# A change to a kernel

A Trainium2 kernel in raw Bass. Each change is traced through the code before it is run; then its result is given, and at the end why.

## The inputs

From the reference program:

~~~python
D_MODEL = 1024
BATCH = 1
SEQ = 256
DEPTH = 2
CHUNK = 64
N_MIXERS = 2
LRU_WIDTH = D_MODEL
LRU_BLOCKS = 8
LRU_BLOCK = LRU_WIDTH // LRU_BLOCKS
CONV_WIDTH = 4
LRU_C = 8.0
FOX_HEADS = 16
FOX_HEAD_DIM = D_MODEL // FOX_HEADS
Q_BLOCK = 2 * CHUNK
D_FF = 7 * D_MODEL // 2
N_EXPERTS = 8
TOP_K = 2
RMS_EPS = 1e-6
N_LRU = (DEPTH + 1) // 2
N_FOX = DEPTH // 2
N_DENSE = (DEPTH + 1) // 2
N_MOE = DEPTH // 2
kernel_name = "hybrid_rglru_fox_moe_trunk"
_drawn_inputs = setup_inputs
def setup_inputs(seed: int = 0) -> dict:
    key = jax.random.key(seed)
    ks = jax.random.split(key, 24)
    f32 = jnp.float32
    nrm = lambda k, shape, s: jax.random.normal(k, shape, f32) * s
    D = D_MODEL
    u = jax.random.uniform(ks[8], (N_LRU, LRU_WIDTH), f32, minval=0.9, maxval=0.999)
    a0 = u ** (1.0 / LRU_C)
    log_lambda = jnp.log(a0) - jnp.log1p(-a0)
    return {
        "x": nrm(ks[0], (BATCH, SEQ, D), 1.0),
        "norm_mix": 1.0 + nrm(ks[1], (DEPTH, D), 0.01),
        "norm_ffn": 1.0 + nrm(ks[2], (DEPTH, D), 0.01),
        "lru_w_in": nrm(ks[3], (N_LRU, D, 2 * LRU_WIDTH), D ** -0.5),
        "lru_conv_w": nrm(ks[4], (N_LRU, CONV_WIDTH, LRU_WIDTH), CONV_WIDTH ** -0.5),
        "lru_conv_b": nrm(ks[5], (N_LRU, LRU_WIDTH), 0.01),
        "lru_w_a": nrm(ks[6], (N_LRU, LRU_BLOCKS, LRU_BLOCK, LRU_BLOCK), LRU_BLOCK ** -0.5),
        "lru_b_a": nrm(ks[7], (N_LRU, LRU_WIDTH), 0.01),
        "lru_w_x": nrm(ks[9], (N_LRU, LRU_BLOCKS, LRU_BLOCK, LRU_BLOCK), LRU_BLOCK ** -0.5),
        "lru_b_x": nrm(ks[10], (N_LRU, LRU_WIDTH), 0.01),
        "lru_log_lambda": log_lambda,
        "lru_w_out": nrm(ks[11], (N_LRU, LRU_WIDTH, D), LRU_WIDTH ** -0.5),
        "fox_w_in": nrm(ks[12], (N_FOX, D, 4 * D + FOX_HEADS), D ** -0.5),
        "fox_b_f": jax.random.uniform(ks[13], (N_FOX, FOX_HEADS), f32, minval=1.0, maxval=6.0),
        "fox_q_gain": 1.0 + nrm(ks[14], (N_FOX, FOX_HEAD_DIM), 0.01),
        "fox_k_gain": 1.0 + nrm(ks[15], (N_FOX, FOX_HEAD_DIM), 0.01),
        "fox_w_out": nrm(ks[16], (N_FOX, D, D), D ** -0.5),
        "ffn_w_gate": nrm(ks[17], (N_DENSE, D, D_FF), D ** -0.5),
        "ffn_w_up": nrm(ks[18], (N_DENSE, D, D_FF), D ** -0.5),
        "ffn_w_down": nrm(ks[19], (N_DENSE, D_FF, D), D_FF ** -0.5),
        "moe_router": nrm(ks[20], (N_MOE, D, N_EXPERTS), D ** -0.5),
        "moe_w_gate": nrm(ks[21], (N_MOE, N_EXPERTS, D, D_FF), D ** -0.5),
        "moe_w_up": nrm(ks[22], (N_MOE, N_EXPERTS, D, D_FF), D ** -0.5),
        "moe_w_down": nrm(ks[23], (N_MOE, N_EXPERTS, D_FF, D), D_FF ** -0.5),
    }
def setup_inputs(seed=0):
    import zlib
    import numpy as np
    out = dict(_drawn_inputs(seed))
    spreads = {}
    factors = {'lru_b_a': 8.0, 'lru_b_x': 4.031, 'fox_q_gain': 4.012, 'fox_k_gain': 4.042}
    for name, (base, spread) in spreads.items():
        noise = np.random.default_rng([zlib.crc32(name.encode()), seed]).standard_normal(out[name].shape)
        drawn = base * np.exp(spread * noise) if base else spread * noise
        out[name] = __import__('jax').numpy.asarray(drawn.astype(out[name].dtype))
    for name, factor in factors.items():
        out[name] = (out[name] * factor).astype(out[name].dtype)
    return out
~~~

## The kernel

This version passes the check below. Parts that the changes do not touch are left out, as marked.

~~~python
from contextlib import ExitStack
import concourse.bass as bass
from concourse import mybir
P = 128
D = 1024
KT = D // P
T = 256
TT = T // P
F = 3584
CW = 512
UK = 4
FC = F // CW
H = 16
HD = D // H
# ... lines 15 to 22 left out
RR = 6
FFN_UNITS = FC * 6
# ... lines 25 to 44 left out
def group_table(jobs):
    units, place = [], {}
# ... lines 47 to 66 left out
def at(count, per, i):
    return count if i is None else i * per + count
class Group:
    def __init__(self, kinds, first, groups, i=None):
        self.kinds, self.jobs, self.i, self.m0, self.g0 = kinds, len(kinds), i, first, groups
        self.table, self.place = TABLES[kinds]
    def units(self, n):
        return at(self.m0 + n, 2 * FFN_UNITS, self.i)
# ... lines 75 to 82 left out
    def landed(self, pos):
# ... lines 84 to 90 left out
    return EARLY.index(m) if group in (None, FIRST_H) and m in EARLY else None
# ... lines 92 to 96 left out
def hybrid_trunk(nc, x, norm_mix, norm_ffn, lru_w_in, lru_conv_w, lru_conv_b, lru_w_a, lru_b_a, lru_w_x, lru_b_x,
                 lru_log_lambda, lru_w_out, fox_w_in, fox_b_f, fox_q_gain, fox_k_gain, fox_w_out, ffn_w_gate,
                 ffn_w_up, ffn_w_down, moe_router, moe_w_gate, moe_w_up, moe_w_down, out):
    with ExitStack() as ctx:
        def sem(name):
            return ctx.enter_context(nc.semaphore(name))
        def sb(name, shape, dt=F32, where=None):
            return (where or ctx).enter_context(nc.sbuf_tensor(name, shape, dt))
        ps = ctx.enter_context(nc.psum_tensor("ps", [P, 8, CW], F32))
        raw = sb("raw", [P, RR, UK * CW])
        whi = sb("whi", [P, HR, UK * CW], F32R)
        wlo = sb("wlo", [P, LR, UK * CW], F32R)
        X = sb("X", [P, TT, D])
        with ExitStack() as r3:
            rows3 = sb("rows3", [P, 3 * D], where=r3)
        with ExitStack() as l3:
            yl_hi, yl_lo = (sb(s, [P, D], F32R, where=l3) for s in ("yl_hi", "yl_lo"))
            xl = sb("xl", [P, KT, P], F32R, where=l3)
        sb("rows3_home", [P, 3 * D])
        xn = rows3[:, 0:TT * D].rearrange("p (t d) -> p t d", t=TT)
        junk = rows3[:, TT * D:]
        hT_hi = sb("hT_hi", [P, KT, T], F32R)
        hT_lo = sb("hT_lo", [P, KT, T], F32R)
        ident = sb("ident", [P, P])
# ... lines 121 to 123 left out
        mask = sb("mask", [P, T])
        mask_r = sb("mask_r", [P, T], F32R)
# ... lines 126 to 128 left out
        par = sb("par", [P, 96])
# ... lines 130 to 134 left out
        rstd = sb("rstd", [P, 8])
        mhalf = sb("mhalf", [P, H])
        PAR_CONVW, PAR_CONVB, PAR_BA, PAR_BX, PAR_LAM, PAR_MIX, PAR_FFN = 0, 32, 40, 48, 56, 64, 80
        GAIN = [PAR_MIX, PAR_FFN, PAR_MIX + KT, PAR_FFN + KT]
        wf = sb("wf", [P, KT, H])
        wf2 = sb("wf2", [P, KT, 2 * H], F32R)
# ... lines 141 to 143 left out
        nFT = sb("nFT", [P, T], F32R)
# ... lines 145 to 148 left out
        rw = sb("rw", [P, KT, E])
        rw2 = sb("rw2", [P, KT, 2 * E], F32R)
# ... lines 151 to 154 left out
        with ExitStack() as a1:
            xpad = sb("xpad", [P, KT, CONV - 1 + T], where=a1)
            xc = sb("xc", [P, KT, T], where=a1)
            rg = sb("rg", [P, KT, T], where=a1)
            gi = sb("gi", [P, KT, T], where=a1)
            av = sb("av", [P, KT, T], where=a1)
# ... lines 161 to 166 stand in the diff
            fT_lo = sb("fT_lo", [P, 2, 4, T], F32R, where=a2)
        with ExitStack() as a3:
            oT_hi = sb("oT_hi", [P, KT, T], F32R, where=a3)
            oT_lo = sb("oT_lo", [P, KT, T], F32R, where=a3)
            qT = sb("qT", [P, KT, T], where=a3)
            kT = sb("kT", [P, KT, T], where=a3)
# ... lines 173 to 175 left out
        with ExitStack() as a4:
# ... lines 177 to 190 left out
            S = sb("S", [P, TT, 2 * P], F32R, where=a4)
            ST = sb("ST", [P, 2, T], F32R, where=a4)
# ... lines 193 to 206 left out
        qf = xpad[:, :, 0:T]
# ... lines 208 to 216 left out
        LEFT, RIGHT = range(UK), range(UK, KT)
        T_BANK = {"H": (2, 2), "HL": (0, 4)}
        landed = [sem(f"landed{i}") for i in range(RR)]
        hi_done = sem("hi_done")
        lo_done = sem("lo_done")
        used = sem("used")
        x_in, par_in, wax_in, small_in, gb_in = (sem(s) for s in ("x_in", "par_in", "wax_in", "small_in", "gb_in"))
        consts, pow_done, gx_done = sem("consts"), sem("pow_done"), sem("gx_done")
        par_T, xn_T, gate_r, gate_i, f_mm, f_cum, f_T, qk_T, scored, probs_T, pv_done, o_T, routed, slotted = (
            sem(s) for s in ("par_T", "xn_T", "gate_r", "gate_i", "f_mm", "f_cum", "f_T", "qk_T", "scored",
                             "probs_T", "pv_done", "o_T", "routed", "slotted"))
        sumsq, h_hi, lam_exp, small_hi, xp_in, gelu, sig_r, sig_i, a_exp, th_done, mult_done, z_hi = (
            sem(s) for s in ("sumsq", "h_hi", "lam_exp", "small_hi", "xp_in", "gelu", "sig_r", "sig_i", "a_exp",
                             "th_done", "mult_done", "z_hi"))
        f_silu, f_ahi, squared, f_exp, fT_hi_done, qk_done, v_done, g_sig, exped, pT_done, o_hi, w_exp, hn_hi_done = (
            sem(s) for s in ("f_silu", "f_ahi", "squared", "f_exp", "fT_hi_done", "qk_done", "v_done", "g_sig",
                             "exped", "pT_done", "o_hi", "w_exp", "hn_hi_done"))
        chain, par_done, ms_done, xn_done, h_lo, conv_done, lam_neg, lam_done, small_lo, m2_done, z_done, z_lo = (
            sem(s) for s in ("chain", "par_done", "ms_done", "xn_done", "h_lo", "conv_done", "lam_neg", "lam_done",
                             "small_lo", "m2_done", "z_done", "z_lo"))
        x_done, f_act, f_alo, f_neg, f_log, f_negF, fT_lo_done, ssq_done, qn_done, nmax = (
            sem(s) for s in ("x_done", "f_act", "f_alo", "f_neg", "f_log", "f_negF", "fT_lo_done", "ssq_done",
                             "qn_done", "nmax"))
        o_done, o_lo, hn_done, hn_lo_done, picked, w_diff, blocks, zeros, edges, qkg_done, const_r = (
            sem(s) for s in ("o_done", "o_lo", "hn_done", "hn_lo_done", "picked", "w_diff", "blocks",
                             "zeros", "edges", "qkg_done", "const_r"))
        m_T, m_TS, m_gat = (sem(s) for s in ("m_T", "m_TS", "m_gat"))
        m_scat = [sem(f"m_scat{j}") for j in range(2)]
        m_yhi, m_silu, m_thi, m_ST, m_xh = (sem(s) for s in ("m_yhi", "m_silu", "m_thi", "m_ST", "m_xh"))
        m_ylo, m_acc, m_act, m_tlo, m_S, m_xl, m_col, m_fin = (
            sem(s) for s in ("m_ylo", "m_acc", "m_act", "m_tlo", "m_S", "m_xl", "m_col", "m_fin"))
        l_gcopy, l_gsum, l_silu, l_ucopy, l_usum, l_act, l_T, l_thi, l_tlo = (
# ... lines 249 to 254 stand in the diff
        def swiglu_units(gate, up, dn):
            def d(c):
                return [(dn, c * UK, j) for j in range(2)]
            for c in range(FC):
# ... lines 259 to 286 left out
        block = ctx.enter_context(nc.Block())
        @block.sync
        def _(sp):
            for t in range(TT):
                sp.dma_start(X[:, t], x[0, t * P:(t + 1) * P, :]).then_inc(x_in, 16)
# ... lines 292 to 299 stand in the diff
                    sp.dma_start(wax[:, 0], lru_w_a[0].rearrange("h i j -> i h j")).then_inc(wax_in, 16)
                    sp.dma_start(wax[:, 1], lru_w_x[0].rearrange("h i j -> i h j")).then_inc(wax_in, 16)
            def expert_load(group, i, experts):
                job, matrix, row, col, width = group.table[i]
                tiles = UK * CW // width
                src = expert_w[matrix][bass.ds(experts[job], 1), row * P:(row + tiles) * P, col:col + width].rearrange(
                    "o (k p) n -> p (o k) n", p=P)
                m = group.m0 + i
                n = early_at(m, group)
                if n is not None:
# ... lines 310 to 316 stand in the diff
                expert_load(FIRST_H, i, (0,))
            sp.wait_ge(probs_T, 12)
            expert_load(FIRST_H, EARLY[0] - N_MOE, (0,))
            for i in (5, 6):
                expert_load(FIRST_H, i, (0,))
            sp.wait_ge(o_T, 4)
            expert_load(FIRST_H, EARLY[1] - N_MOE, (0,))
            for i in range(7, FFN_UNITS):
                if N_MOE + i not in EARLY:
                    expert_load(FIRST_H, i, (0,))
            def expert_at(col):
                return sp.value_load(ids[0:1, col], min_val=0, max_val=E - 1)
            sp.wait_ge(blocks, 1)
            second = expert_at(slice(2, 3))
            for i in range(FFN_UNITS):
                expert_load(SECOND_H, i, (second,))
            loops = sp.value_load(nblk_i[0:1, 0:1], min_val=LOOPS, max_val=LOOPS_MAX)
            def pair_loads(n):
                experts = tuple(expert_at(bass.ds(n * 2 + 4 + job, 1)) for job in range(2))
                for i in range(2 * FFN_UNITS):
                    expert_load(Group("HL", PAIRS_M, 2, n), i, experts)
            pair_loads(0)
            with sp.Fori(1, loops) as n:
                pair_loads(n)
            pair_loads(loops)
            for n in range(4):
                j, t = n // 2, n % 2
                sp.wait_ge(m_fin, n + 1)
                sp.dma_start(out[0, t * P:(t + 1) * P, j * CW:(j + 1) * CW], X[:, t, j * CW:(j + 1) * CW]
                             ).then_inc(out_done, 16)
            sp.wait_ge(out_done, 64)
        @block.gpsimd
        def _(pool):
            pool.memset(ident[:], 0.0).then_inc(consts, 1)
# ... lines 351 to 357 left out
            pool.affine_select(out=ident[:], in_=ident[:], compare_op=ALU.not_equal, fill=1.0, base=0,
# ... lines 359 to 361 left out
            pool.affine_select(out=mask[:, P:T], in_=mask[:, P:T], compare_op=ALU.is_ge, fill=NEG, base=0,
                               pattern=[[-1, P]], channel_multiplier=1).then_inc(consts, 1)
            pool.memset(nFT[:].bitcast(F32), 0.0).then_inc(consts, 1)
            def rms_pow(r):
                pool.wait_ge(ms_done, r + 1)
                pool.tensor_tensor(rstd[:, 2 * r:2 * r + 2], ms[:, 2 * r:2 * r + 2], mhalf[:, 0:2],
                                   ALU.pow).then_inc(pow_done, 1)
# ... lines 369 to 373 left out
            for half in range(2):
                for i, g in enumerate((fox_q_gain, fox_k_gain)):
# ... lines 376 to 383 left out
            for cc in range(4):
                pool.wait_ge(ssq_done, 2 * cc + 2)
                pool.tensor_tensor(ssq[:, 2], ssq[:, 1], mhalf[:], ALU.pow).then_inc(pow_done, 1)
                pool.wait_ge(pow_done, 3 + 2 * cc + 1)
                pool.tensor_tensor(ssq[:, 2].rearrange("p (t h) -> p t h", t=TT),
                                   ssq[:, 2].rearrange("p (t h) -> p t h", t=TT),
                                   rstd[:, 4:6].unsqueeze(2).to_broadcast([P, TT, 8]), ALU.mult).then_inc(pow_done, 1)
            pool.wait_ge(o_T, 4)
            pool.dma_start(gb[:], norm_ffn[1].partition_broadcast(P)).then_inc(gb_in, 16)
            pool.wait_ge(x_done, 6)
            pool.memset(tab[:], 0.0).then_inc(zeros, 1)
            pool.memset(ST[:, 1].bitcast(F32), 0.0).then_inc(zeros, 1)
            pool.memset(weight[:], 0.0).then_inc(zeros, 1)
# ... lines 397 to 403 stand in the diff
                while first + nxt[0] <= min(first + n, last):
                    m = first + nxt[0]
                    n_early = early_at(m, group)
                    if n_early is not None:
                        src = early[n_early]
                        act.wait_ge(early_in[n_early], 16)
                    else:
                        pos = raw_place(m, group)[0]
                        src = raw[:, pos % RR]
                        act.wait_ge(landed[pos % RR], (group or FIRST_H).landed(pos))
                    if m >= HR:
                        act.wait_ge(used, (group or FIRST_H).units(m - HR + 1 - (group or FIRST_H).m0))
                    nc.scalar.activation(whi[:, m % HR], src, ACT.Copy).then_inc(hi_done, 1)
                    nxt[0] += 1
            def squares(r):
                nc.scalar.activation(junk[:], X[:, 0, :], ACT.Square, accum_out=ss[:, 2 * r:2 * r + 1]
                                     ).then_inc(sumsq, 1)
            def stream_squares(r, half):
                for t in range(TT):
                    act.wait_ge(x_done, 2 * r - 1 + half)
                    act.wait_ge(sumsq, 4 * r - 3 + 2 * half + t)
                    nc.scalar.activation(junk[:, 0:CW], X[:, t, half * CW:(half + 1) * CW], ACT.Square,
                                         accum_out=ssh[:, r % 2, half, t:t + 1]).then_inc(sumsq, 1)
            def transposed_hi(r, ks=range(KT)):
                for k in ks:
                    act.wait_ge(xn_T, 4 * r + k // 2 + 1)
                    nc.scalar.activation(hT_hi[:, k], ps[:, T_BANK0[r] + k // 2, (k % 2) * T:(k % 2 + 1) * T], ACT.Copy,
                                         scale=par[:, GAIN[r] + k:GAIN[r] + k + 1]).then_inc(h_hi, 1)
            for load in par_loads[0:4]:
# ... lines 433 to 441 stand in the diff
            for ch in range(2):
                hi_to(2 * ch + 3)
                act.wait_ge(used, 2 * ch + 2)
                for i in range(2):
                    bank = 4 + 2 * ch + i
                    nc.scalar.activation(xpad[:, 4 * ch + 2 * i:4 * ch + 2 * i + 2, CONV - 1:],
                                         ps[:, bank].rearrange("p (c t) -> p c t", t=T), ACT.Copy).then_inc(xp_in, 1)
            for ch in range(2):
                hi_to(6 + ch)
                for ready, done, dst, par0, bank0 in ((gate_r, sig_r, rg, PAR_BA, 4), (gate_i, sig_i, gi, PAR_BX, 6)):
                    for i in range(4):
                        c = 4 * ch + i
                        act.wait_ge(ready, 2 * (c // 2) + 2)
                        nc.scalar.activation(dst[:, c], ps[:, bank0 + i // 2, (i % 2) * T:(i % 2 + 1) * T],
                                             ACT.Sigmoid, bias=par[:, par0 + c:par0 + c + 1]).then_inc(done, 1)
            act.wait_ge(lam_done, 2)
            act.wait_ge(sig_r, KT)
            for c in range(KT):
                nc.scalar.activation(av[:, c], rg[:, c], ACT.Exp, scale=lt[:, 4, c:c + 1]).then_inc(a_exp, 1)
                nc.scalar.activation(rg[:, c], rg[:, c], ACT.Tanh, scale=lt[:, 5, c:c + 1]).then_inc(th_done, 1)
# ... lines 462 to 466 left out
            for ch in range(2):
                act.wait_ge(used, 2 * ch + 6)
# ... lines 469 to 471 left out
            for g in range(2):
                act.wait_ge(z_done, g + 1)
                nc.scalar.activation(hT_hi[:, 4 * g:4 * g + 4], yb[:, 4 * g:4 * g + 4], ACT.Copy).then_inc(z_hi, 1)
# ... lines 475 to 478 left out
            nc.scalar.activation(wf2[:, :, 0:H], wf[:], ACT.Copy).then_inc(small_hi, 1)
            nc.scalar.activation(rw2[:, :, 0:E], rw[:], ACT.Copy).then_inc(small_hi, 1)
# ... lines 481 to 483 left out
            transposed_hi(1, LEFT)
            hi_to(N_FFN + 2)
            stream_squares(1, 1)
            transposed_hi(1, RIGHT)
            act.wait_ge(pow_done, 2)
            for c in range(FC):
                hi_to(N_FFN + base(c) + (4 if c else 5))
                act.wait_ge(used, N_FFN + base(c) + (2 if c else 3))
                if c:
                    act.wait_ge(ff_T, c)
                for t in range(TT):
                    nc.scalar.activation(sil[:, t], ps[:, t], ACT.Silu, scale=rstd[:, 2 + t:3 + t]).then_inc(f_silu, 1)
                hi_to(N_FFN + base(c) + 7)
                act.wait_ge(ff_T, c + 1)
                nc.scalar.activation(fT_hi[:, c % 2].rearrange("p c t -> p (c t)"),
                                     ps[:, 2:4].rearrange("p b n -> p (b n)"), ACT.Copy).then_inc(f_ahi, 1)
# ... lines 500 to 505 left out
            for cc in range(5):
# ... lines 507 to 509 left out
                act.wait_ge(used, m + 1)
# ... lines 511 to 520 left out
                if 1 <= cc <= 4:
                    q = cc - 1
                    dst = (qT if q < 2 else kT)[:, 4 * (q % 2):4 * (q % 2) + 4]
                    act.wait_ge(qk_T, q + 1)
                    act.wait_ge(qkg_done, 1)
                    nc.scalar.activation(dst.rearrange("p c t -> p (c t)"),
                                         ps[:, 2 * q:2 * q + 2].rearrange("p b n -> p (b n)"), ACT.Copy,
                                         scale=qkg[:, q // 2:q // 2 + 1]).then_inc(qk_done, 1)
                if cc == 4:
                    for t in range(TT):
                        nc.scalar.activation(V[:, t, 0:CW], ps[:, bank + t], ACT.Copy,
                                             scale=rstd[:, 4 + t:5 + t]).then_inc(v_done, 1)
                if cc == 2:
                    act.wait_ge(f_T, 1)
                    nc.scalar.activation(nFT[0:H, :], ps[0:H, 0, 0:T], ACT.Copy).then_inc(fT_hi_done, 1)
# ... lines 536 to 549 left out
            def probs_hi(*rounds):
                for r in rounds:
# ... lines 552 to 554 left out
                    nc.scalar.activation(pT[:, r % 2].rearrange("p a k -> p (a k)"),
                                         ps[:, 3 * (1 - r // 3 % 2) + r % 3], ACT.Copy).then_inc(pT_done, 1)
            def late_values_hi():
                act.wait_ge(used, N_FOX + 14)
# ... lines 559 to 561 left out
            def gate_sigmoid(half):
                act.wait_ge(used, N_FOX + 12 + 4 * half)
# ... lines 564 to 566 left out
            def outputs_T_hi(*rounds):
                for r in rounds:
                    act.wait_ge(o_T, r + 1)
                    nc.scalar.activation(oT_hi[:, 2 * r:2 * r + 2].rearrange("p k t -> p (k t)"), ps[:, O_BANKS[r]],
                                         ACT.Copy).then_inc(o_hi, 1)
# ... lines 572 to 608 left out
            for t in range(TT):
                act.wait_ge(hn_done, t + 1)
                nc.scalar.activation(hn_hi[:, t], hn[:, t], ACT.Copy).then_inc(hn_hi_done, 1)
# ... lines 612 to 617 left out
            def gathered_hi(group):
                act.wait_ge(m_gat, group.nth(1, 2))
                if group.jobs == 1:
                    nc.scalar.activation(xg_hi[:].rearrange("p k s -> p (k s)"), both(4), ACT.Copy).then_inc(m_xh, 1)
                else:
                    nc.scalar.activation(xg_hi[:], pair_view()[:, :, 0:P], ACT.Copy)
                    nc.scalar.activation(xl[:, :, 0:HD], pair_view()[:, :, P:P + HD], ACT.Copy).then_inc(m_xh, 1)
            def gathered_lo(group):
                act.wait_ge(m_gat, group.nth(2, 2))
                if group.jobs == 1:
                    nc.scalar.activation(xg_lo[:].rearrange("p k s -> p (k s)"), both(6), ACT.Copy).then_inc(m_xl, 1)
                else:
                    nc.scalar.activation(xg_lo[:], pair_view()[:, :, 0:P], ACT.Copy)
                    nc.scalar.activation(xl[:, :, HD:P], pair_view()[:, :, P:P + HD], ACT.Copy).then_inc(m_xl, 1)
            def y_to_hi(job, done, weighed):
                act.wait_ge(used, done)
# ... lines 634 to 636 left out
            def silu(group, p):
                act.wait_ge(used, group.units(group.unit("G", 0, p, -1) + 1))
                nc.scalar.activation(gt[:, 0:PAIR_W[p]], both(4, PAIR_W[p]), ACT.Silu).then_inc(m_silu, 1)
            def act_T_hi(group, p):
                bank = T_BANK[group.kinds][p > 0]
                act.wait_ge(m_T, group.nth(p + 1, PAIRS))
                nc.scalar.activation(aT_hi[:, p % 2].rearrange("p a s -> p (a s)")[:, 0:PAIR_W[p]],
                                     both(bank, PAIR_W[p]), ACT.Copy).then_inc(m_thi, 1)
            def light_copy(group, kind, p):
                act.wait_ge(used, group.units(group.unit(kind, 1, p, -1) + 1))
# ... lines 647 to 692 left out
            def pair(group, following):
                unit = group.unit
                nxt[0] = 2
                y_to_hi(1, group.units(-1), group.nth(0))
                hi_to(2, group)
                y_to_hi(0, group.units(0), group.nth(0))
# ... lines 699 to 725 left out
                if following is None:
                    hi_to(2 * FFN_UNITS - 1, group)
# ... lines 728 to 735 left out
            pair(Group("HL", PAIRS_M, 2, 0), Group("HL", PAIRS_M + 2 * FFN_UNITS, 3, 0))
            with act.Fori(1, loops) as n:
                pair(Group("HL", PAIRS_M, 2, n), Group("HL", PAIRS_M + 2 * FFN_UNITS, 3, n))
            last = Group("HL", PAIRS_M, 2, loops)
            pair(last, None)
            y_to_hi(1, last.units(2 * FFN_UNITS - 1), last.nth(1))
            for h in range(2):
                act.wait_ge(*((left_done, 1), (used, last.units(2 * FFN_UNITS)))[h])
                nc.scalar.activation(y_hi[0][:, h * CW:(h + 1) * CW], ps[:, h], ACT.Copy, scale=weight[:, 0:1]
                                     ).then_inc(m_yhi, 1)
        @block.tensor
# ... lines 747 to 753 stand in the diff
                        mm(dst(t), hi, whi[:, m % HR, k * CW:(k + 1) * CW], start=first and k == 0, stop=False)
                        mm(dst(t), hi, wlo[:, m % LR, k * CW:(k + 1) * CW], start=False, stop=False)
                        ins = mm(dst(t), lo, whi[:, m % HR, k * CW:(k + 1) * CW], start=False, stop=last and k == UK - 1)
                        if between is not None:
# ... lines 758 to 765 stand in the diff
                        kk = half * UK + k
                        wh, wl = (w[:, m % n, k * CW + c * P:k * CW + (c + 1) * P] for w, n in ((whi, HR), (wlo, LR)))
                        mm(dst, wh, hT_hi[:, kk], start=half == 0 and k == 0 and c % 2 == 0, stop=False,
                           skip_group_check=True)
                        mm(dst, wh, hT_lo[:, kk], start=False, stop=False, skip_group_check=True)
                        ins = mm(dst, wl, hT_hi[:, kk], start=False, stop=half == 1 and k == UK - 1,
                                 skip_group_check=True)
                ins.then_inc(used, 1)
            def transposes(src, done, banks=(0, 1, 2, 3), k0=0):
                for n, bank in enumerate(banks):
                    for k in range(2):
                        for t in range(TT):
                            ins = nc.tensor.transpose(ps[:, bank, k * T + t * P:k * T + (t + 1) * P],
                                                      src(t, k0 + 2 * n + k), ident[:])
                    ins.then_inc(done, 1)
            def of_xn(t, k):
                return xn[:, t, k * P:(k + 1) * P]
            def stream_transposes(r, half):
                pe.wait_ge(x_done, 2 * r - 1 + half)
                bank = T_BANK0[r] + 2 * half
                transposes(lambda t, k: X[:, t, k * P:(k + 1) * P], xn_T, (bank, bank + 1), UK * half)
            def of_hT(k, t):
                return hT_hi[:, k, t * P:(t + 1) * P], hT_lo[:, k, t * P:(t + 1) * P]
            pe.wait_ge(consts, 9)
# ... lines 790 to 797 stand in the diff
                        c = 4 * ch + i
                        if g == 0:
                            pe.wait_ge(conv_done, c + 1)
                        if i == 0 and ch:
# ... lines 802 to 812 stand in the diff
                    pe.wait_ge(xp_in, 4)
                    for ch in range(2):
                        lru_gates(ch)
            for i in range(4):
                if i < 2:
# ... lines 818 to 824 left out
            def ffn_transposes(c):
                pe.wait_ge(f_act, 2 * c + 2)
                for k in range(UK):
                    for t in range(TT):
                        ins = nc.tensor.transpose(ps[:, 2 + k // 2, (k % 2) * T + t * P:(k % 2) * T + (t + 1) * P],
                                                  sil[:, t, k * P:(k + 1) * P], ident[:])
# ... lines 831 to 836 left out
            pe.wait_ge(h_lo, 12)
# ... lines 838 to 840 left out
            pe.wait_ge(h_lo, 16)
# ... lines 842 to 880 left out
            for cc in range(5):
# ... lines 882 to 889 left out
                for half in range(2):
                    if cc == 0:
                        pe.wait_ge(h_lo, 16 + 4 * half + 4)
# ... lines 893 to 897 left out
                if cc == 2:
# ... lines 899 to 901 left out
                    mm(ps[:, 7, 64 + H:64 + 2 * H], upper[:], fx[:, 7, 1], start=False, stop=True,
                       skip_group_check=True).then_inc(f_cum, 1)
                if 1 <= cc <= 4:
                    qk_transposes(cc - 1)
            def scores(i, *parts):
                s, p = i // 2, i % 2
                rows = slice(p * HD, (p + 1) * HD)
                for qt in range(TT):
                    for part in range(1 + qt):
# ... lines 911 to 919 left out
                        mm(ps[:, bank].rearrange("p (j k) -> p j k", k=w)[:, :, w - P:w], ident_r[:],
                           mask_r[:, P:T].unsqueeze(1).to_broadcast([P, CW // w, P]), start=False, stop=False,
                           skip_group_check=True)
                        for n, j in enumerate(js):
                            c = 4 * s + j
                            dst = ps[:, bank, n * w:(n + 1) * w]
                            qs = slice(qt * P, (qt + 1) * P)
                            ins = mm(dst, qT[rows, c, qs], kT[rows, c, 0:w], start=False, stop=True,
                                     skip_group_check=True)
# ... lines 929 to 938 left out
            def values(*rounds):
                for r in rounds:
# ... lines 941 to 943 left out
                    for a in range(4):
# ... lines 945 to 948 left out
                        dst = ps[:, 3 * (1 - i % 2), (4 * qt + j) * HD:(4 * qt + j + 1) * HD]
                        ins = mm(dst, pT[:, r % 2, a], V[:, kt, vs], start=r % 3 == 0 and a == 0, stop=kt == qt,
                                 skip_group_check=True)
# ... lines 952 to 1037 left out
            def router(ks):
                for k in ks:
                    pe.wait_ge(h_lo, 24 + k + 1)
                    for t in range(TT):
                        hi, lo = of_hT(k, t)
                        for n, a in enumerate((hi, lo)):
                            ins = mm(ps[:, 7, t * 2 * E:(t + 1) * 2 * E], a, rw2[:, k],
                                     start=t == 0 and k == 0 and n == 0, stop=k == KT - 1 and n == 1,
                                     skip_group_check=True)
# ... lines 1047 to 1052 left out
            router(RIGHT).then_inc(routed, 1)
# ... lines 1054 to 1064 left out
            mm(ps[:, 7, 64:64 + E], ones[:], sel[:, 1], start=False, stop=True,
               skip_group_check=True).then_inc(slotted, 1)
            keep_busy(4)
            def gather(group, part):
# ... lines 1069 to 1071 left out
                for k in range(KT):
                    bank = 4 + k // per + (2 * part if group.jobs == 1 else 0)
                    for t in range(TT):
                        ins = mm(ps[:, bank, k % per * wide:(k % per + 1) * wide], h[:, t, k * P:(k + 1) * P],
                                 S[:, t, 0:wide], start=k % per == 0 and t == 0, stop=t == 1, skip_group_check=True)
                ins.then_inc(m_gat, 1)
            def scatter(jobs, j):
                for t in range(TT):
                    for job in jobs:
                        for q, y in enumerate((y_hi[job], y_lo[job])):
                            ins = mm(ps[:, 2 * j + t], ST[:, job, t * P:(t + 1) * P], y[:, j * CW:(j + 1) * CW],
                                     start=job == jobs[0] and q == 0, stop=job == jobs[-1] and q == 1)
                ins.then_inc(m_scat[j], 1)
            def selection_transposes(group):
                for job in range(group.jobs):
                    for t in range(TT):
                        mm(ps[:, 0, job * T + t * P:job * T + (t + 1) * P], S[:, t, job * P:(job + 1) * P],
                           ident_r[:], start=job == 0 and t == 0, stop=True, skip_group_check=True)
                for job in range(group.jobs):
                    for t in range(TT):
                        ins = mm(ps[:, 1, 2 * job:2 * job + 2], S[:, t, job * P:(job + 1) * P].bitcast(F32),
                                 cols[:, TT + t], start=job == 0 and t == 0, stop=t == 1, skip_group_check=True)
                ins.then_inc(m_TS, 1)
            def act_transposes(group, p):
                bank = T_BANK[group.kinds][p > 0]
                pe.wait_ge(m_act, group.nth(p + 1, PAIRS))
                for a in range(PAIR_W[p] // P):
                    ins = nc.tensor.transpose(ps[:, bank + a // 4, a % 4 * P:(a % 4 + 1) * P],
                                              gt[:, a * P:(a + 1) * P], ident[:])
                ins.then_inc(m_T, 1)
            def light_transposes(group, p):
                pe.wait_ge(l_act, group.light(p + 1, PAIRS))
                for a in range(PAIR_W[p] // P):
                    ins = nc.tensor.transpose(ps[:, (6 if p else 2) + a // 4, a % 4 * P:(a % 4 + 1) * P],
                                              gl[:, a * P:(a + 1) * P], ident[:])
                ins.then_inc(l_T, 1)
            def light_sum(group, kind, p):
                copied, summed = (l_gcopy, l_gsum) if kind == "G" else (l_ucopy, l_usum)
                pe.wait_ge(copied, group.light(p + 1, PAIRS))
                for h in range(PAIR_W[p] // CW):
                    ins = mm(ps[:, 6 + h], shift[HD:P], gl_lo[:, h * CW:(h + 1) * CW], start=False, stop=True,
                             skip_group_check=True)
                ins.then_inc(summed, 1)
# ... lines 1115 to 1121 stand in the diff
                        cols = slice(k * D + h * CW, k * D + (h + 1) * CW)
                        mm(ps[:, h], hi, whi[:, hs, cols], start=False, stop=False)
                        mm(ps[:, h], hi, wlo[:, ls, cols], start=False, stop=False)
                        ins = mm(ps[:, h], lo, whi[:, hs, cols], start=False, stop=k == UK // 2 - 1)
                    ins.then_inc((left_done, used)[h], 1)
# ... lines 1127 to 1133 stand in the diff
                    hi, lo = src(k)
                    for h in range(width // CW):
                        cols = slice(k * width + h * CW, k * width + (h + 1) * CW)
                        mm(ps[:, bank + h], hi, whi[:, hs, cols], start=first and k == 0, stop=False)
                        mm(ps[:, bank + h], hi, wlo[:, ls, cols], start=False, stop=False)
                        ins = mm(ps[:, bank + h], lo, whi[:, hs, cols], start=False, stop=last and k == tiles - 1)
                ins.then_inc(used, 1)
# ... lines 1141 to 1147 stand in the diff
                    for h in range(width // CW):
                        cols = slice(k * width + h * CW, k * width + (h + 1) * CW)
                        mm(ps[:, bank + h], src(k), whi[:, hs, cols], start=first and k == 0, stop=False)
                        ins = mm(ps[:, bank + h], src(k), wlo[:, ls, cols], start=False, stop=last and k == tiles - 1)
                ins.then_inc(used, 1)
# ... lines 1153 to 1169 left out
            def single(group, following):
                pe.wait_ge(m_xh, group.nth(1))
                pe.wait_ge(m_xl, group.nth(1))
                for p in range(PAIRS):
# ... lines 1174 to 1179 left out
                    if p == 0 and group is SECOND_H:
# ... lines 1181 to 1186 left out
                    for n in range(PAIR_U[p]):
                        half_unit(group, "U", 0, p, n)
                        if p == 0 and n == 1:
                            if group is SECOND_H:
# ... lines 1191 to 1209 left out
            def pair(group, following):
# ... lines 1211 to 1260 left out
                if following is not None:
# ... lines 1262 to 1264 left out
                if following is not None:
# ... lines 1266 to 1268 left out
                if following is not None:
# ... lines 1270 to 1280 left out
            pair(Group("HL", PAIRS_M, 2, 0), Group("HL", PAIRS_M + 2 * FFN_UNITS, 3, 0))
            with pe.Fori(1, loops) as n:
                pair(Group("HL", PAIRS_M, 2, n), Group("HL", PAIRS_M + 2 * FFN_UNITS, 3, n))
# ... lines 1284 to 1286 left out
            for job in (1, 0):
                for j in range(2):
                    pe.wait_ge(m_ylo, last.twice(5 + j if job == 0 else 4))
                    for t in range(TT):
                        for q, y in enumerate((y_hi[job], y_lo[job])):
                            ins = mm(ps[:, 4 + 2 * j + t], ST[:, job, t * P:(t + 1) * P], y[:, j * CW:(j + 1) * CW],
                                     start=job == 1 and q == 0, stop=job == 0 and q == 1)
                        if job == 0:
                            ins.then_inc(m_scat[j], 1)
        @block.vector
        def _(dve):
            links = [0]
            def link(ins):
# ... lines 1300 to 1312 stand in the diff
                        dve.wait_ge(used, m - LR + 1 if group is None else group.units(nxt[0] - LR + 1))
                    nc.vector.tensor_tensor(wlo[:, m % LR], src, whi[:, m % HR].bitcast(F32),
                                            ALU.subtract).then_inc(lo_done, 1)
                    nxt[0] += 1
            def mean_squares(r):
                nc.vector.tensor_tensor_reduce(xn[:, 1], X[:, 1], X[:, 1], 1.0, 0.0, ALU.mult, ALU.add,
# ... lines 1319 to 1323 left out
            def stream_mean_squares(r, half):
                dve.wait_ge(sumsq, 4 * r - 1 + 2 * half)
                m = ms[:, 2 * r:2 * r + 2]
                if half == 0:
                    link(nc.vector.tensor_scalar(m, ssh[:, r % 2, 0], 1.0 / D, EPS, ALU.mult, ALU.add))
# ... lines 1329 to 1342 stand in the diff
                                                   in1=hT_hi[:, k].bitcast(F32), op0=ALU.mult, op1=ALU.subtract
                                                   ).then_inc(h_lo, 1)
            def log1p(y, tmp):
                den, s, s2 = tmp
                link(nc.vector.tensor_scalar(den, y, 2.0, None, ALU.add))
# ... lines 1348 to 1354 left out
                link(nc.vector.scalar_tensor_tensor(out=den, in0=den, scalar=1.0, in1=s, op0=ALU.add, op1=ALU.mult))
                return den
            def add_to_x(bank, j):
                xj = X[:, :, j * CW:(j + 1) * CW]
                nc.vector.tensor_tensor(xj, ps[:, bank:bank + 2], xj, ALU.add).then_inc(x_done, 1)
# ... lines 1360 to 1371 stand in the diff
                                           ).then_inc(lam_neg, 1)
            dve.wait_ge(lam_exp, 1)
            half_log = log1p(lt[:, 1], (lt[:, 2], lt[:, 3], lt[:, 4]))
            link(nc.vector.tensor_scalar(lt[:, 3], lam, -1.0, 0.0, ALU.mult, ALU.max))
# ... lines 1376 to 1380 left out
            for ch in range(2):
                lo_to(2 * ch + 3)
                cs = range(4 * ch, 4 * ch + 4)
                for w in range(CONV):
                    for c in cs:
                        src = xpad[:, c, w:w + T]
                        scale = par[:, PAR_CONVW + 8 * w + c:PAR_CONVW + 8 * w + c + 1]
                        if w == 0:
                            dve.wait_ge(xp_in, c // 2 + 1)
                            ins = nc.vector.tensor_scalar(xc[:, c], src, scale, par[:, PAR_CONVB + c:PAR_CONVB + c + 1],
                                                          ALU.mult, ALU.add)
                        else:
                            ins = nc.vector.scalar_tensor_tensor(out=xc[:, c], in0=src, scalar=scale, in1=xc[:, c],
# ... lines 1394 to 1396 left out
                        elif c == cs[-1]:
# ... lines 1398 to 1428 left out
            nc.vector.tensor_copy(ident_r[:], ident[:]).then_inc(const_r, 1)
            nc.vector.tensor_tensor(head_row[:], ident[:, 0:H], ident[:, 32:32 + H], ALU.add).then_inc(const_r, 1)
            nc.vector.tensor_copy(mask_r[:], mask[:]).then_inc(const_r, 1)
            nc.vector.tensor_copy(shift[HD:P, 0:HD], ident[HD:P, HD:P]).then_inc(const_r, 1)
            nc.vector.tensor_copy(shift[HD:P, HD:P], ident[HD:P, 0:HD]).then_inc(const_r, 1)
# ... lines 1434 to 1437 left out
            for j in range(2):
                lo_to(N_IN + 2 * j + 3)
                dve.wait_ge(used, N_IN + 2 * j + 2)
# ... lines 1441 to 1453 left out
            dve.wait_ge(pow_done, 2)
            for c in range(FC):
                lo_to(N_FFN + base(c) + 5)
                dve.wait_ge(used, N_FFN + base(c) + 4)
# ... lines 1458 to 1468 left out
            dve.wait_ge(used, N_FOX - 1)
# ... lines 1470 to 1472 left out
            dve.wait_ge(used, N_FOX)
# ... lines 1474 to 1477 left out
            dve.wait_ge(pow_done, 3)
            link(nc.vector.tensor_tensor(rms2, rstd[:, 4:6], rstd[:, 4:6], ALU.mult))
            link(nc.vector.tensor_scalar(rms2, rms2, 1.0 / HD, None, ALU.mult))
            for cc in range(5):
# ... lines 1482 to 1513 left out
                if cc < 4:
                    dve.wait_ge(pow_done, 3 + 2 * cc + 2)
# ... lines 1516 to 1578 left out
            for j in range(2):
                lo_to(N_MOE + j)
                dve.wait_ge(used, N_FOXOUT + j + 3)
# ... lines 1582 to 1595 left out
            dve.wait_ge(pow_done, 12)
# ... lines 1597 to 1684 left out
            def y_to_lo(job, count):
                dve.wait_ge(m_yhi, count)
# ... lines 1687 to 1693 left out
            def product(group, p):
                n, bank = PAIR_W[p], 6 if group.jobs == 1 else 4
                dve.wait_ge(used, group.units(group.unit("U", 0, p, -1) + 1))
# ... lines 1697 to 1820 left out
~~~

## The check

Each version is built for the chip and then run in the instruction-level simulator with its race detector on. The run must end, and the outputs must be finite and agree with the reference within bounds. A version can fail by a data race, a semaphore race, a deadlock, NaN or inf, wrong values, a read of memory that it has not written, or a refusal by the build. The simulator fills memory that was never written with NaN and refuses most reads of bytes that still belong to an earlier tile.

## Change 1, to the kernel above

~~~diff
--- before.py
+++ after.py
@@ -161,6 +161,7 @@
             yb = sb("yb", [P, KT, T], where=a1)
             wax = yb[:].rearrange("p k t -> p (k t)").rearrange("p (g c j) -> p g c j", g=2, c=KT)
             lt = sb("lt", [P, 6, 8], where=a1)
+            h_f = sb("h_f", [P, UK, T], where=a1)
         with ExitStack() as a2:
             sil = sb("sil", [P, TT, CW], where=a2)
             fT_hi = sb("fT_hi", [P, 2, 4, T], F32R, where=a2)
@@ -249,6 +250,7 @@
             sem(s) for s in ("l_gcopy", "l_gsum", "l_silu", "l_ucopy", "l_usum", "l_act", "l_T", "l_thi", "l_tlo"))
         out_done, sumsq_v, par_in2, ff_T = sem("out_done"), sem("sumsq_v"), sem("par_in2"), sem("ff_T")
         left_done = sem("left_done")
+        h_f_done, xn_act = sem("h_f_done"), sem("xn_act")
         early_in = [sem(f"early_in{i}") for i in range(len(EARLY))]
         def unit_of(w, rows, col):
             return w[rows * P:(rows + UK) * P, col * CW:(col + 1) * CW].rearrange("(k p) n -> p k n", p=P)
@@ -292,8 +294,10 @@
             for load in par_loads[4:]:
                 sp.dma_start(*load).then_inc(par_in2, 16)
             for n, (w, rows, col) in enumerate(front_units()):
-                if n >= RR:
-                    sp.wait_ge(lo_done, n - RR + 1)
+                if n == RR:
+                    sp.wait_ge(used, 1)
+                elif n > RR:
+                    sp.wait_ge(lo_done, n - RR)
                 sp.dma_start(raw[:, n % RR].rearrange("p (k n) -> p k n", k=UK), unit_of(w, rows, col)
                              ).then_inc(landed[n % RR], 16)
                 if n == 4:
@@ -310,7 +314,7 @@
                     sp.dma_start(early[n].rearrange("p (k n) -> p k n", k=tiles), src).then_inc(early_in[n], 16)
                 else:
                     pos, before = raw_place(m, group)
-                    sp.wait_ge(lo_done, group.units(before + 1 - group.m0))
+                    sp.wait_ge(lo_done, group.units(before - group.m0))
                     sp.dma_start(raw[:, pos % RR].rearrange("p (k n) -> p k n", k=tiles), src
                                  ).then_inc(landed[pos % RR], 16)
             for i in range(5):
@@ -397,7 +401,7 @@
             rms_pow(3)
         @block.scalar
         def _(act):
-            nxt = [0]
+            nxt = [1]
             def hi_to(n, group=None):
                 first = 0 if group is None else group.m0
                 last = N_MOE + LR - 1 if group is None else first + group.jobs * FFN_UNITS - 1
@@ -433,9 +437,16 @@
                 act.dma_start(*load).then_inc(par_in, 16)
             act.wait_ge(x_in, 32)
             squares(0)
-            hi_to(0)
+            act.wait_ge(pow_done, 1)
+            nc.scalar.activation(xn[:, 1], X[:, 1], ACT.Copy, scale=rstd[:, 1:2]).then_inc(xn_act, 1)
             act.wait_ge(par_done, 1)
-            transposed_hi(0)
+            for k in LEFT:
+                act.wait_ge(xn_T, k // 2 + 1)
+                nc.scalar.activation(h_f[:, k], ps[:, k // 2, (k % 2) * T:(k % 2 + 1) * T], ACT.Copy,
+                                     scale=par[:, GAIN[0] + k:GAIN[0] + k + 1]).then_inc(h_f_done, 1)
+            transposed_hi(0, RIGHT)
+            hi_to(1)
+            transposed_hi(0, LEFT)
             hi_to(2)
             act.wait_ge(lam_neg, 1)
             nc.scalar.activation(lt[:, 1], lt[:, 0], ACT.Exp).then_inc(lam_exp, 1)
@@ -747,7 +758,7 @@
         def _(pe):
             mm = nc.tensor.matmul
             def tokens_unit(m, b, src, k0, tiles, dst, first, last, steps=range(UK), between=None):
-                pe.wait_ge(lo_done, at(m + 1, FFN_UNITS, b))
+                pe.wait_ge(lo_done, at(m, FFN_UNITS, b))
                 for k in steps:
                     for t in range(tiles):
                         hi, lo = src(k0 + k, t)
@@ -758,8 +769,18 @@
                             between(k * tiles + t)
                     if k == UK - 1:
                         ins.then_inc(used, 1)
+            def landed_unit(bank):
+                pe.wait_ge(landed[0], 16)
+                for c in range(4):
+                    dst = ps[:, bank + c // 2, (c % 2) * T:(c % 2 + 1) * T]
+                    for k in range(UK):
+                        if c == 0:
+                            pe.wait_ge(h_f_done, k + 1)
+                        ins = mm(dst, raw[:, 0, k * CW + c * P:k * CW + (c + 1) * P], h_f[:, k],
+                                 start=k == 0 and c % 2 == 0, stop=False, skip_group_check=True)
+                ins.then_inc(used, 1)
             def weights_unit(m, bank, half):
-                pe.wait_ge(lo_done, m + 1)
+                pe.wait_ge(lo_done, m)
                 for c in range(4):
                     dst = ps[:, bank + c // 2, (c % 2) * T:(c % 2 + 1) * T]
                     for k in range(UK):
@@ -790,8 +811,13 @@
             pe.wait_ge(par_in, 16 * 4)
             pe.wait_ge(par_in2, 16 * 3)
             nc.tensor.transpose(ps[:, 7, 0:96], par_rows[:], ident[0:96, 0:96]).then_inc(par_T, 1)
-            pe.wait_ge(xn_done, 2)
-            transposes(of_xn, xn_T)
+            for t, done in enumerate((xn_done, xn_act)):
+                pe.wait_ge(done, 1)
+                for k in range(KT):
+                    ins = nc.tensor.transpose(ps[:, k // 2, k % 2 * T + t * P:k % 2 * T + (t + 1) * P], of_xn(t, k),
+                                              ident[:])
+                    if t == 1 and k % 2 == 1:
+                        ins.then_inc(xn_T, 1)
             def lru_gates(ch):
                 for g, (bank0, done, read) in enumerate(((4, gate_r, sig_r), (6, gate_i, sig_i))):
                     for i in range(4):
@@ -802,11 +828,11 @@
                             pe.wait_ge(read, 4)
                         mm(ps[:, bank0 + i // 2, (i % 2) * T:(i % 2 + 1) * T], wax[:, g, c], xc[:, c],
                            start=i % 2 == 0, stop=True, skip_group_check=True).then_inc(done, 1)
-            for n in range(8):
-                if n < 2:
-                    pe.wait_ge(h_lo, 4 * n + 4)
-                if n == 0:
-                    pe.wait_ge(par_done, 1)
+            pe.wait_ge(par_done, 1)
+            landed_unit(4)
+            for n in range(1, 8):
+                if n < 3:
+                    pe.wait_ge(h_lo, 4 * n)
                 weights_unit(n, (4, 6, 0, 2)[n // 2], n % 2)
                 if n == 4:
                     pe.wait_ge(wax_in, 32)
@@ -1115,7 +1141,7 @@
             def last_unit(group, p, n):
                 i = group.unit("D", 0, p, n)
                 hs, ls = (group.m0 + i) % HR, (group.m0 + i) % LR
-                pe.wait_ge(lo_done, group.units(i + 1))
+                pe.wait_ge(lo_done, group.units(i))
                 for h in range(2):
                     for k in range(UK // 2):
                         hi, lo = aT_hi[:, p % 2, 2 * n + k], aT_lo[:, p % 2, 2 * n + k]
@@ -1127,7 +1153,7 @@
             def heavy_unit(group, i, src, bank, first, last, middle):
                 tiles, width = UK * CW // group.table[i][4], group.table[i][4]
                 hs, ls = (group.m0 + i) % HR, (group.m0 + i) % LR
-                pe.wait_ge(lo_done, group.units(i + 1))
+                pe.wait_ge(lo_done, group.units(i))
                 for k in range(tiles):
                     if middle is not None and k == tiles // 2:
                         light_sum(group, *middle)
@@ -1141,7 +1167,7 @@
             def light_unit(group, i, src, bank, first, last, middle):
                 tiles, width = UK * CW // group.table[i][4], group.table[i][4]
                 hs, ls = (group.m0 + i) % HR, (group.m0 + i) % LR
-                pe.wait_ge(lo_done, group.units(i + 1))
+                pe.wait_ge(lo_done, group.units(i))
                 for k in range(tiles):
                     if middle is not None and k == tiles // 2:
                         light_sum(group, *middle)
@@ -1300,13 +1326,13 @@
                 links[0] += 1
                 ins.then_inc(chain, 1)
                 dve.wait_ge(chain, links[0])
-            nxt = [0]
+            nxt = [1]
             def lo_to(n, group=None):
                 first = 0 if group is None else group.m0
                 last = N_MOE + LR - 1 if group is None else first + group.jobs * FFN_UNITS - 1
                 while first + nxt[0] <= min(first + n, last):
                     m = first + nxt[0]
-                    dve.wait_ge(hi_done, m + 1 if group is None else group.units(nxt[0] + 1))
+                    dve.wait_ge(hi_done, m if group is None else group.units(nxt[0]))
                     n_early = early_at(m, group)
                     src = raw[:, raw_place(m, group)[0] % RR] if n_early is None else early[n_early]
                     if m >= LR:
@@ -1329,14 +1355,9 @@
                 else:
                     nc.vector.scalar_tensor_tensor(out=m, in0=ssh[:, r % 2, 1], scalar=1.0 / D, in1=m, op0=ALU.mult,
                                                    op1=ALU.add).then_inc(ms_done, 1)
-            def normalise(r, count):
-                dve.wait_ge(pow_done, count)
-                for t in range(TT):
-                    nc.vector.tensor_scalar(xn[:, t], X[:, t], rstd[:, 2 * r + t:2 * r + t + 1], None, ALU.mult
-                                            ).then_inc(xn_done, 1)
             def transposed_lo(r, ks=range(KT)):
                 for k in ks:
-                    dve.wait_ge(h_hi, 8 * r + 2 * (k // 2) + 2)
+                    dve.wait_ge(h_hi, 8 * r + 2 * (k // 2) + 2 if r else (k + UK) % KT // 2 * 2 + 2)
                     nc.vector.scalar_tensor_tensor(out=hT_lo[:, k],
                                                    in0=ps[:, T_BANK0[r] + k // 2, (k % 2) * T:(k % 2 + 1) * T],
                                                    scalar=par[:, GAIN[r] + k:GAIN[r] + k + 1],
@@ -1360,12 +1381,14 @@
             dve.wait_ge(x_in, 32)
             mean_squares(0)
             nc.vector.memset(xpad[:, :, 0:CONV - 1], 0.0).then_inc(edges, 1)
-            normalise(0, 1)
+            dve.wait_ge(pow_done, 1)
+            nc.vector.tensor_scalar(xn[:, 0], X[:, 0], rstd[:, 0:1], None, ALU.mult).then_inc(xn_done, 1)
             dve.wait_ge(par_T, 1)
             nc.vector.tensor_copy(par[:], ps[:, 7, 0:96]).then_inc(par_done, 1)
-            lo_to(0)
             dve.wait_ge(par_done, 1)
-            transposed_lo(0)
+            transposed_lo(0, RIGHT)
+            lo_to(1)
+            transposed_lo(0, LEFT)
             lo_to(2)
             lam = par[:, PAR_LAM:PAR_LAM + KT]
             nc.vector.scalar_tensor_tensor(out=lt[:, 0], in0=lam, scalar=-1.0, in1=lam, op0=ALU.mult, op1=ALU.min
~~~

### Trace

1. Hunks in order.
 - `h_f` [P, UK, T] F32 joins region a1 (4 × 256 × 4 = 4096 bytes per partition).
 - New semaphores `h_f_done` and `xn_act`.
 - SP front loads: slot 0 refill waits `used` 1, later ones `lo_done` n - RR.
 - `expert_load`: the `lo_done` count drops by one.
 - ACT: `nxt = [1]`; ACT makes `xn[:, 1]`, then `h_f`, then `hT_hi` RIGHT before LEFT.
 - PE: `tokens_unit`, `weights_unit`, `last_unit`, `heavy_unit` and `light_unit` wait one less on `lo_done`; new `landed_unit` on banks 4 and 5; the first transposes go t-outer over banks 0 to 3; the unit loop starts at 1.
 - DVE: `nxt = [1]`, one less on `hi_done`, `normalise` removed, only `xn[:, 0]` made, `transposed_lo(0)` in two parts with a rotated count.

2. Does the space hold? The visible a1 tiles are xpad 8288, xc, rg, gi, av and yb 8192 each, lt 192, plus 4096 for h_f. Regions a1 to a4 each close before the next opens and so share a base. The tiles of a4 and HR and LR are left out, so the total cannot be formed. The growth is small and may sit under a larger a3 or a4.

3. Is `xn[:, 1]` written in order? ACT waits `pow_done` 1, raised by `rms_pow(0)`'s pow on both columns of `rstd[:, 0:2]`. Pool waited for `ms_done` 1, and DVE makes `ms` from the result of the reduce that scribbles on `xn[:, 1]`. The lines between (1319 to 1323) are left out, but the mean needs that result, so the scribble precedes ACT's write provided the link there is a wait. `squares(0)` writes `junk`, which is `rows3[:, 2*D:]` and disjoint from `xn[:, 1]`. ACT reads `X[:, 1]` after `x_in` 32. PE reads t = 0 after `xn_done` 1, t = 1 after `xn_act` 1. The enumerated waits have the right producer for each half.

4. Transposes: t = 0 writes k = 0..7 into banks 0..3 at column k%2*256; t = 1 writes at +128 and increments at k = 1, 3, 5, 7, giving `xn_T` 1..4. Is bank k//2 complete at `xn_T` k//2 + 1? All t = 0 writes were issued earlier, and the tensor engine page says MATMULs complete in program order, so yes. ACT then reads bank 0 while PE writes bank 1 onwards: different banks.

5. `h_f`: ACT waits `par_done` 1, then for k = 0..3 reads banks 0, 0, 1, 1 after `xn_T` 1, 1, 2, 2, incrementing `h_f_done` to 4. PE waits `h_f_done` k + 1 in c == 0, so c = 1..3 are covered. The bytes are written under that name before the read. Aliased tiles of a2 end at 4096 + 16384 = 20480 bytes, below `h_f`. In a3 the printed heads and V belong to a phase behind many `used` waits that follow unit 0. The unprinted tiles there cannot be examined.

6. `landed_unit(4)`: are the operands legal? `raw` is F32 and `h_f` is F32, the same pairing as `wax` with `xc`; lhsT is [P, 128], rhs [P, 256], and output is 256 columns inside one bank. `pe.wait_ge(landed[0], 16)` is met by load 0 only: the second increment on landed[0] comes from load n = 6, which waits `used` 1, raised after this wait. No other increment can meet it.
 Accumulation: c = 0, k = 0 starts bank 4 and clears its bits; c = 1 has start False on columns 256..511, where bits are clear, so it overwrites and then adds. c = 2 starts bank 5. `weights_unit(1, 4, 1)` has half 1, so start is False everywhere and it adds k 4..7 and stops. The sum of halves is complete, and unit 0 in plain fp32 loses no precision. The order of the old loop, banks (4, 6, 0, 2)[n // 2], is preserved.

7. Order of `hT`. ACT's RIGHT gives `h_hi` 1..4 and LEFT 5..8. DVE waits by (k + 4) % 8 // 2 * 2 + 2: k = 4, 5 give 2; k = 6, 7 give 4; k = 0, 1 give 6; k = 2, 3 give 8. Each matches the count at which both tiles of that bank are written.
 Is there an ACT and DVE bank collision? At `h_hi` 2 DVE reads bank 2 while ACT is on bank 3 or later banks 0 and 1; at 4 DVE reads bank 3; at 6 bank 0 while ACT reads bank 1; at 8 ACT has left. The earlier `h_f` reads of banks 0 and 1 precede RIGHT on ACT. The PSUM rule of one engine per bank × quadrant is kept.
 For r >= 1 the old formula starts from 8, and eight increments still come in round 0.

8. PE unit waits: n = 1 waits `h_lo` 4, the RIGHT half, and reads kk 4..7. n = 2 waits `h_lo` 8 and reads kk 0..3. From n = 3 on both are met. Bank 0 is overwritten at n = 4, after `h_lo` 8, hence after all reads of banks 0 to 3. Banks 6 and 7 are written at n = 2; bank 7's `par` copy ended before `pe.wait_ge(par_done, 1)`.

9. Conversion counts. Unit 1 is the first `hi_done` and `lo_done` increment, so after unit m both stand at m. DVE's wait for m needs `hi_done` m; in a group `units(nxt[0])` is m0 + nxt plus the loop term, again m. PE's `lo_done` waits are m, and `units(i)` is m0 + i. `used` still counts unit 0, since `landed_unit` increments once, so the HR and LR waits m - HR + 1 and m - LR + 1 and all `used` waits elsewhere keep their meaning. `nxt` is a unit index, not a count, so resets such as `nxt[0] = 2` are unaffected.

10. Raw slots. Load n = 6 fills slot 0 after `used` 1, when PE has read it. Load 7 waits `lo_done` 1: unit 1's low part is done, and it came after the high part. Load 8 waits 2, and so on. `expert_load` waits `units(before - m0)`, that is `before` plus the loop term, the count once unit `before` is low-converted. The loop form subtracts the same one on every trip. Unit 0 is never a `before` there, because slot 0 is refilled by front loads. Remaining direct waits on `lo_done` or `hi_done` in lines left out cannot be checked.

11. Does the new order cycle? ACT: `sumsq`, then DVE `ms_done`, Pool `pow_done`, ACT `xn_act` and DVE `xn_done`. DVE then waits `par_T`, which PE issued before its xn transposes, so `par_done` arrives. ACT makes `h_f`; PE runs `landed_unit`, needing only `par_done`, load 0 and `h_f`. ACT RIGHT needs `xn_T` 4, available. ACT `hi_to(1)` and DVE `lo_to(1)` need load 1 and at most `used` 1, which PE raises without them. PE then needs `h_lo` 4 and `lo_done` 1, both from DVE, whose LEFT part waits on ACT's LEFT. ACT's LEFT waits on nothing from PE's unit 1. `hi_to(2)` could need at most `used` 2 even with HR of 1, and unit 1 supplies that. No cycle forms.

12. Later writers. `hT_hi` is rewritten after `z_done`, far behind the PE reads. `X[:, 1]` is rewritten by `add_to_x`, after PE units that descend from `xn_act`, so ACT's read is ordered. Removing `normalise` matters only if another call exists; the printed later rounds use `stream_transposes` straight from X, and no printed line calls it.

13. Weighing: the riskiest new access is PE's direct read of `raw[:, 0]` against the refill; `sp.wait_ge(used, 1)` at n == RR closes it, and the start and stop pattern closes its sum. Residual risk is in the uncomputed space and unprinted waits. The forecast is that the version passes.

Verdict before the run: it passes the check (chance of passing: 84 in 100).

### Result

The version passed the check. It also gave the right result on a Trainium2 chip.

## Why change 1 passed

A near version failed with a data race:

~~~text
PsumBankConflict: PSUM bank conflict (core 0): DVE READ(ps) and the earlier Activation READ(ps) both use PSUM bank 2, partitions 0-31, and nothing orders them: the earlier instruction is Activation instruction #12 and engine DVE is only synchronized with Activation instructions through #11.
Prior Instruction I-2142 : ACT Activation wait:S[xn_T]>=3 out=[dt.float32r@hT_hi_set+1280:[[2048, 128], [1, 256]]] in=[dt.float32@ps_set+1280:[[4096, 128], [1, 256]], 0, dt.float32@par_set+69:[[96, 128], [1, 1]], 0] func=ActivationFunctionType.Copy  update:S[h_hi]++1
[cut]
~~~

From that version to this one:

~~~diff
--- before.py
+++ after.py
@@ -1358,5 +1358,5 @@
             def transposed_lo(r, ks=range(KT)):
                 for k in ks:
-                    dve.wait_ge(h_hi, 8 * r + 2 * (k // 2) + 2 if r else (k + UK) % KT + 1)
+                    dve.wait_ge(h_hi, 8 * r + 2 * (k // 2) + 2 if r else (k + UK) % KT // 2 * 2 + 2)
                     nc.vector.scalar_tensor_tensor(out=hT_lo[:, k],
                                                    in0=ps[:, T_BANK0[r] + k // 2, (k % 2) * T:(k % 2 + 1) * T],
~~~

It holds because the rotated wait in `transposed_lo` still keeps DVE off a PSUM bank that ACT is reading. In round 0 ACT now runs `transposed_hi(0, RIGHT)` before LEFT, so `h_hi` reaches 2 after bank 2, 4 after bank 3, 6 after bank 0 and 8 after bank 1. The new count `(k + UK) % KT // 2 * 2 + 2` gives 2, 2, 4, 4 for k = 4..7 and 6, 6, 8, 8 for k = 0..3. Each wait is met only when both tiles of that bank have been read by ACT.

The near version used `(k + UK) % KT + 1`. For k = 4 that is 1, which covers only ACT's own k = 4 read. Its message names ACT's read at `ps_set+1280` after `xn_T>=3`: 1280 = 2 * 512 + 256, so bank 2, k = 5. DVE was synchronized only through the Activation instruction before it. The values of hT_hi were ready, but the bank was not free. DVE's side is likely the k = 4 read, since the message does not print that instruction.

The rule comes from the message and from the Trainium skill's PSUM page: two engines on one bank and quadrant collide, reads against reads included, so waits must go by bank and not by address.

The trace in hindsight. The forecast was right. Step 7 decided it: it lists the waits as 2, 4, 6 and 8 and ties them to "the count at which both tiles of that bank are written", then asks the ACT and DVE bank question, which is what the near version got wrong. Step 13 ranks the direct read of `raw[:, 0]` as the riskiest access; it is closed by `sp.wait_ge(used, 1)`. Step 2 (the space total), step 3 (the link after the reduce), step 5 (the unprinted a3 tiles), step 9 and step 10 (unprinted `hi_done` and `lo_done` waits, and `raw_place`) and step 12 (other calls of `normalise`) rested on left-out lines. The pass settles the space, the missing calls and the unseen waits for this build and simulator run; the correct chip result agrees.

To carry over. When a change reorders one engine's reads of PSUM tiles and a second engine reads the same tiles behind a counted semaphore, recompute each count in the new order and round it up to the last tile of the bank, even where both accesses only read.
